# A change to a kernel

A Trainium2 kernel in Tile. Each change is traced through the code before it is run; then its result is given, and at the end why.

## The inputs

From the reference program:

~~~python
D_MODEL = 2048
BATCH = 1
SEQ = 256
DEPTH = 1
DEC_BATCH = 8
DEC_SEQ = 1
PAST_LEN = 2048
PAGE_SIZE = 128
HEAD_DIM = 64
ATT_WIDTH = D_MODEL // 2
N_Q_HEADS = ATT_WIDTH // HEAD_DIM
N_KV_HEADS = 4
GQA_GROUP = N_Q_HEADS // N_KV_HEADS
KV_WIDTH = N_KV_HEADS * HEAD_DIM
RWKV_WIDTH = D_MODEL - ATT_WIDTH
RWKV_HEADS = RWKV_WIDTH // HEAD_DIM
WINDOW = 128
BLOCK = 128
N_BUCKETS = 32
MAX_DISTANCE = 128
DECAY_LORA = 64
AAA_LORA = 64
GATE_LORA = 128
D_FF = 5504
ATT_COLS = ATT_WIDTH + 2 * KV_WIDTH
SHIFT_COLS = 3 * RWKV_WIDTH + DECAY_LORA + AAA_LORA + GATE_LORA
IN_COLS = ATT_COLS + SHIFT_COLS
RMS_EPS = 1e-5
GN_EPS = 64e-5
FFN_RES = 0.5
kernel_name = "hymba_swa_sink_rwkv7_macaron_step"
~~~

The reference program's inputs, by name, type and shape:

~~~text
x_prompt: float32 [1, 256, 2048]
x_sample: float32 [8, 1, 2048]
cache_k: float32 [1, 8, 128, 4, 64]
cache_v: float32 [1, 8, 128, 4, 64]
state_wkv: float32 [1, 8, 16, 64, 64]
state_shift: float32 [1, 8, 3328]
rel_bias: float32 [32, 16]
ffn1_norm: float32 [1, 2048]
ffn1_w_gate: float32 [1, 2048, 5504]
ffn1_w_up: float32 [1, 2048, 5504]
ffn1_w_down: float32 [1, 5504, 2048]
mix_norm: float32 [1, 2048]
w_in: float32 [1, 2048, 4864]
attn_sinks: float32 [1, 16]
shift_mu: float32 [1, 3328]
decay_w0: float32 [1, 1024]
decay_w2: float32 [1, 64, 1024]
aaa_a0: float32 [1, 1024]
aaa_a2: float32 [1, 64, 1024]
gate_g2: float32 [1, 128, 1024]
key_k: float32 [1, 1024]
key_a: float32 [1, 1024]
bonus_r_k: float32 [1, 16, 64]
ln_x_w: float32 [1, 1024]
ln_x_b: float32 [1, 1024]
w_out: float32 [1, 2048, 2048]
ffn2_norm: float32 [1, 2048]
ffn2_w_gate: float32 [1, 2048, 5504]
ffn2_w_up: float32 [1, 2048, 5504]
ffn2_w_down: float32 [1, 5504, 2048]
final_norm: float32 [2048]
~~~

## The kernel

This version passes the check below. Parts that the changes do not touch are left out, as marked.

~~~python
import math
from contextlib import ExitStack, nullcontext
import numpy as np
import concourse.bass as bass
import concourse.tile as tile
from concourse import mybir
F32 = mybir.dt.float32
F32R = mybir.dt.float32r
AF = mybir.ActivationFunctionType
ALU = mybir.AluOpType
AX = mybir.AxisListType
P = 128
NP = 256
NB = 8
T = NP + NB
D = 2048
KD = 16
FF = 5504
NF = 43
NPAIR = 8
NSH = 26
NIN = 38
HALF = (slice(0, 64), slice(64, 128))
PARTS = [8, 7, 7, 7, 7, 7]
BATCH = [2, 2, 2, 2]
CH, NRAW, NHL = 4, 6, 4
NACC, NM = 3, 5
NS, NO, NY, NH, NT, NLD = 38, 8, 8, 40, 18, 6
NWARM = 14
NGM, NKR, NUV, NTT, NBT = 10, 5, 3, 2, 5
NSTEP = 4
DWAIT = (8,8,8,4)
PW = (2, 1, 3, 2, 2)
ALPHA = math.exp(-0.5)
LKV = 26
SEQ = [('b', 0), ('b', 1), ('b', 2), ('b', 3), ('kv', 0), ('kv', 1), ('kv', 2), ('kv', 3), ('q', 0), ('q', 1), ('q', 2), ('q', 3), ('q', 4), ('q', 5), ('q', 6), ('q', 7)]
NSO = (12, 13)
PASS = [[0,1,2,3],[4,5,6,7],[8,9,10,11,12,13,14,15]]
VG1, VGM, VG2, VGF = 0, 16, 32, 48
VMU, VKK, VKA, VA0, VRK, VLW, VLB, VSK, VSD = 64, 90, 98, 106, 114, 122, 130, 138, 154
NVEC = 155
CID, CBO, CCM, CTR, CMK = 0, 128, 256, 384, 512
def body(tc, I, O):
    nc = tc.nc
    V, A, G, TE, SP = nc.vector, nc.scalar, nc.gpsimd, nc.tensor, nc.sync
    cnt = [0]
    def uid(s):
        cnt[0] += 1
        return f"{s}{cnt[0]}"
    def tt(e, out, a, b, op):
        return e.tensor_tensor(out=out, in0=a, in1=b, op=op)
    def stt(out, a, s, b, op0, op1):
        return V.scalar_tensor_tensor(out=out, in0=a, scalar=s, in1=b, op0=op0, op1=op1)
    def ts(e, out, a, s1, op0, s2=None, op1=None):
        k = {} if op1 is None else dict(op1=op1)
        e.tensor_scalar(out=out, in0=a, scalar1=s1, scalar2=s2, op0=op0, **k)
    def act(out, in_, f, **k):
        return A.activation(out=out, in_=in_, func=f, **k)
    def bc(ap, shape):
        return ap.broadcast_to(list(shape))
    def mm(out, lhsT, rhs, start=True, stop=True, **k):
        TE.matmul(out, lhsT, rhs, start=start, stop=stop, **k)
    tasks = []
    def tick(hold=()):
        for g in list(tasks):
            if g not in hold and next(g, tasks) is tasks:
                tasks.remove(g)
    def drain(only, hold=()):
        while any(g in only for g in tasks):
            tick(hold)
    def spawn(g):
        tasks.append(g)
        return g
    def pause(n):
        for _ in range(n):
            yield
    with ExitStack() as ctx:
        cp = ctx.enter_context(tc.tile_pool(name="cp", bufs=1))
        sp = ctx.enter_context(tc.tile_pool(name="sp", bufs=1))
        wp = ctx.enter_context(tc.tile_pool(name="wp", bufs=1))
        pp = ctx.enter_context(tc.tile_pool(name="pp", bufs=1, space=bass.MemoryType.PSUM))
        dp = ctx.enter_context(tc.tile_pool(name="dp", bufs=1, space=bass.MemoryType.DRAM))
        cur = [None]
        def slot(shape=(P, T), dt=F32, tag="s"):
            return sp.tile(list(shape), dt, tag=tag, bufs={"s": NS, "o": NO, "y": NY}[tag], name=uid(tag))
        def tmp(shape=(P, T), dt=F32):
            pool, n = cur[0]
            return pool.tile(list(shape), dt, tag="t", bufs=n, name=uid("t"))
        def acc():
            return pp.tile([P, 512], F32, tag="acc", bufs=NACC, name=uid("acc"))
        def mp():
            return pp.tile([P, 512], F32, tag="m", bufs=NM, name=uid("m"))
        def chunk(src, n, e, ahead=True):
            w = n * P
            with tc.high_priority() if ahead else nullcontext():
                raw = wp.tile([P, CH * P], F32, tag="raw", bufs=NRAW, name=uid("raw"))
                hi = wp.tile([P, CH * P], F32R, tag="hi", bufs=NHL, name=uid("hi"))
                lo = wp.tile([P, CH * P], F32R, tag="lo", bufs=NHL, name=uid("lo"))
                SP.dma_start(raw[:, :w], src)
                A.copy(hi[:, :w], raw[:, :w])
                tt(e, lo[:, :w], raw[:, :w], hi[:, :w].bitcast(F32), ALU.subtract)
            return hi, lo
        def gemm(ps, src, xs, step=None, rng=None, ahead=True):
            n = len(xs)
            for k0 in range(0, n, CH):
                k1 = min(n, k0 + CH)
                if rng and k0 not in rng:
                    continue
                hi, lo = chunk(src[:, k0 * P:k1 * P], k1 - k0, V, ahead)
                for k in range(k0, k1):
                    xh, xl = xs[k]
                    c = slice((k - k0) * P, (k - k0 + 1) * P)
                    mm(ps[:, :T], hi[:, c], xh, k == 0, False)
                    mm(ps[:, :T], hi[:, c], xl, False, False)
                    mm(ps[:, :T], lo[:, c], xh, False, k == n - 1)
                if step:
                    step()
        vec = cp.tile([P, NVEC], F32, name="vec")
        C = cp.tile([P, 640], F32, name="C")
        ss = cp.tile([P, NSH, NB], F32, name="ss")
        ones = cp.tile([P, P], F32, name="ones")
        G.memset(ones, 1.0)
        eps = cp.tile([P, 2], F32, name="eps")
        G.memset(eps[:, 0:1], 1e-5)
        G.memset(eps[:, 1:2], 64e-5)
        act(eps[:, 0:1], eps[:, 0:1], AF.Copy)
        warm = mp()
        for _ in range(NWARM):
            mm(warm[:, :P], ones, ones)
        def vc(i):
            return vec[:, i:i + 1]
        class Norm:
            def __init__(self, col, most=2):
                self.col, self.most, self.xs, self.sums = col, most, [], [[], []]
            def split(self, x, pin=False, tag="s"):
                g = vc(self.col + len(self.xs))
                hi, lo = slot(dt=F32R, tag=tag), slot(dt=F32R, tag=tag)
                keep = tc.keep_in_program_order if pin else lambda i: i
                keep(act(hi, x, AF.Copy, scale=g))
                keep(stt(lo, x, g, hi.bitcast(F32), ALU.mult, ALU.subtract))
                self.xs.append((hi, lo))
            def square(self, x, e=0, pin=False):
                sq = slot(tag="o")
                keep = tc.keep_in_program_order if pin else lambda i: i
                if e:
                    keep(tt(V, sq, x, x, ALU.mult))
                else:
                    keep(act(sq, x, AF.Square))
                self.sums[e].append(sq)
                if len(self.sums[e]) == self.most:
                    a, b, *c = self.sums[e]
                    keep(tt((G, V)[e], b, b, a, ALU.add))
                    self.sums[e] = [b, *c]
            def rstd(self, r):
                ps = mp()
                p = self.sums[0] + self.sums[1]
                for i, q in enumerate(p):
                    mm(ps[:, :T], ones, q, i == 0, i == len(p) - 1)
                act(r, ps[:, :T], AF.Sqrt, scale=1.0 / D, bias=eps[:, 0:1])
                V.reciprocal(r, r)
                return r
        def early(pi):
            keep = tc.keep_in_program_order
            if pi == 1:
                keep(A.dma_start(C, I["cst"]))
                keep(A.dma_start(ss, I["shs"]))
        copies = [(n, c, b) for n, c in (("ks", "ck"), ("vs", "cv")) for b in range(NB)]
        def copy_one():
            n, c, b = copies.pop()
            tc.keep_in_program_order(A.dma_start(O[n][b, 0:127, :], I[c][b, 1:128, :]))
        def ffn(nrm, xr, gu, dn, nxt, load, begin=False, side=None):
            rstd = None
            f0 = 0
            for pi, nf in enumerate(PARTS):
# ... lines 175 to 195 left out
                for f in range(f0 + n0 if first else f0, f0 + nf):
# ... lines 197 to 199 left out
                        def step():
                            for k in [x for _, x in zip(range(2), sq)]:
                                nrm.square(xr[k], k % 2, True)
# ... lines 203 to 217 left out
                    for j, pg, pu in now:
                        E = V if last else G
# ... lines 220 to 239 left out
        def first_ffn(n2):
            n1 = Norm(VG1)
            xr = []
            A.dma_start(vec, I["vec"])
            def load(k0):
                n1.split(xr[k0], k0 >= CH)
            def nxt(o):
                n2.split(xr[o])
                n2.square(xr[o])
                A.dma_start(xsp[o], xr[o])
            with tc.tile_pool(name="f1", bufs=1) as fp:
                cur[0] = (fp, NH)
                for q in range(4):
                    xg = fp.tile([P, 4, T], F32, tag="x", bufs=4, name=uid("x"))
# ... lines 254 to 257 left out
        def dec_state(fp, XD):
            XR = fp.tile([P, 5, 64], F32, name="XR")
# ... lines 260 to 269 left out
            def bj(i):
                return bc(XR[:, i:i + 1, :], shp)
            for k in range(64 // n):
                r = slice(k * n, k * n + n)
                S, t1, t2 = (fp.tile(list(shp), F32, tag="sd", bufs=9, name=uid("sd")) for _ in range(3))
                SP.dma_start(S, I["st"][:, r, :])
                yield
                keep(tt(V, t1, bc(XR[:, 3, r].unsqueeze(2), shp), bj(4), ALU.mult))
                keep(tt(V, S, S, bj(1), ALU.mult))
                keep(tt(V, t2, bc(XR[:, 0, r].unsqueeze(2), shp), bj(2), ALU.mult))
                keep(tt(V, S, S, t2, ALU.subtract))
                keep(tt(V, S, S, t1, ALU.add))
                yield
                SP.dma_start(O["wkvs"][:, r, :], S)
        def mixing(n2, n3, XD):
            with tc.tile_pool(name="mx", bufs=1) as mx:
                cur[0] = (mx, NT)
                return mixing_body(mx, n2, n3, XD)
        def mixing_body(mx, n2, n3, XD):
            def fix(shape, name):
                return mx.tile(list(shape), F32, name=name)
            def ring(shape, tag, bufs):
                return mx.tile(list(shape), F32, tag=tag, bufs=bufs, name=uid(tag))
            def load(src, shape):
                t = ring(shape, "ld", NLD)
                SP.dma_start(t, src)
                return t
            ident, bo, cm = C[:, CID:CID + P], C[:, CBO:CBO + P], C[:, CCM:CCM + P]
            tri, msk = C[:, CTR:CTR + P], C[:, CMK:CMK + P]
            shc = fix((P, NSH, NB + 1), "shc")
            wc = fix((P, NPAIR, 4), "wc")
            tw = fix((65, T), "tw")
            G.memset(tw[64:65, :], 1.0)
            rs = fix((P, T), "rs")
            PJ = [fix((P, 268), f"pj{i}") for i in range(3)]
            for pj in PJ:
                G.memset(pj[:, 0:1], 0.0)
            nmu = fix((P, NSH), "nmu")
            mu = vec[:, VMU:VMU + NSH]
            ts(V, nmu, mu, -1.0, ALU.mult, 1.0, ALU.add)
            tt(V, ss, ss, bc(mu.unsqueeze(2), (P, NSH, NB)), ALU.mult)
            qd = fix((P, 2, NB, 4), "qd")
            nbat = len(BATCH)
            scr = [dp.tile([BATCH[b] * 16, 1024], F32, tag=f"sa{b}", name=f"sa{b}") for b in range(nbat)]
            scr2 = [dp.tile([BATCH[b] * 16, 1024], F32, tag=f"sb{b}", name=f"sb{b}") for b in range(nbat)]
            mixed = [None] * 16
            have = [False]
            def win(t):
                ps = acc()
                gemm(ps, I["win"][t], n2.xs, tick)
                if not have[0]:
                    n2.rstd(rs)
                    have[0] = True
                return ps
            def shifted(t, d):
                ps = win(t)
                pj = PJ[t % 3]
                with tc.high_priority():
                    tt(V, pj[:, 1:1 + T], ps[:, :T], rs, ALU.mult)
                G.tensor_copy(shc[:, t, :], pj[:, NP:NP + NB + 1])
                act(d[:, :NP], pj[:, 0:NP], AF.Copy, scale=vc(VMU + t))
                A.copy(d[:, NP:], ss[:, t, :])
                stt(d, pj[:, 1:1 + T], nmu[:, t:t + 1], d, ALU.mult, ALU.add)
                return d
            la, sgl = fix((P, T), "la"), fix((P, T), "sgl")
            class Batch:
                pass
            def c4(x):
                return x[:, :NP].rearrange("p (c t) -> p c t", c=4)
            def prep(p, bt, k, xrr, xk, xv):
                lw = load(I["lw"][p], (P, 256))
                zp = mp()
                for tb in range(2):
                    mm(zp[:, tb * P:(tb + 1) * P], tw[0:65, tb * P:(tb + 1) * P], lw[0:65, 0:P])
                mm(zp[:, 256:264], lw[0:65, 0:P], tw[0:65, NP:T])
                ap = mp()
                mm(ap[:, :T], lw[:, P:2 * P], la)
                sg, a = tmp(), tmp()
                act(sg, zp[:, :T], AF.Sigmoid)
                act(a, ap[:, :T], AF.Sigmoid, bias=vc(VA0 + p))
                kk, b = tmp(), tmp()
                act(kk, xk, AF.Copy, scale=vc(VKK + p))
                act(b, kk, AF.Square)
# ... lines 353 to 375 left out
                BK, KR = ring((P, 4, 3, 64), "bk", 2), ring((P, 3, 4, 64), "kr", NKR)
# ... lines 377 to 444 left out
                BT = ring((P, 4, P), "BT", NBT)
# ... lines 446 to 451 left out
            def newbatch(i):
                bt = Batch()
                n = BATCH[i]
                bt.i, bt.n, bt.left, bt.p0 = i, n, n, sum(BATCH[:i])
                bt.KR, bt.bv = [None] * n, [None] * n
                bt.Gm = [[None, None] for _ in range(n)]
                bt.BT = [None] * n
                bt.UV = ring((P, 4, n, P), "uv", NUV)
                return bt
            def chain(bt):
# ... lines 462 to 469 left out
                X = ring((ng * nr, 32, 32), "X", 1)
                Y = ring((ng * nr, nj, 32), "Xt", 1)
# ... lines 472 to 475 left out
                TT = ring((P, n * 4, 64), "TT", NTT)
# ... lines 477 to 501 left out
                TN = ring((P, n * 4, 32), "TN", 1)
# ... lines 503 to 528 left out
                W, PT = ring((P, n, 3, 64), "W", 1), ring((P, n, 3, 64), "PT", 1)
                N = ring((P, n, 4, 64), "N", 1)
# ... lines 531 to 573 left out
                S = N[:, :, 0, :]
                for c in range(1, 4):
# ... lines 576 to 590 left out
                    S = Sn
# ... lines 592 to 604 left out
                for k in range(n):
                    p, o = bt.p0 + k, Ys[k]
                    gp = mp()
                    mm(gp[:, :T], g2s[k], sgl)
                    stt(o, o, vc(VLW + p), bt.bv[k], ALU.mult, ALU.add)
                    stt(o, o, vc(VLB + p), gp[:, :T], ALU.add, ALU.mult)
                    mixed[p] = o
                yield
            def gnorm(y):
                yp = mp()
                mm(yp[:, :T], cm, y)
                r = tmp()
                act(r, yp[:, :T], AF.Square)
                yield from pause(PW[3])
                vp = mp()
                mm(vp[:, :T], bo, r)
                act(r, vp[:, :T], AF.Sqrt, scale=1.0 / 64, bias=eps[:, 1:2])
                V.reciprocal(r, r)
                tt(V, y, yp[:, :T], r, ALU.mult)
                yield
            kT, vT, Vt = [None] * 2, [None] * 2, [None] * 2
            kvn = [None] * 2
            def kvtask(w, p, x):
                A.dma_start(O[("kp", "vp")[w]][p], x[:, P:NP])
                yield
                tp = mp()
                TE.transpose(tp[0:8, 256:384], x[:, NP:T], ident)
                if w:
                    for tb in range(2):
                        TE.transpose(tp[:, tb * P:(tb + 1) * P], x[:, tb * P:(tb + 1) * P], ident)
                    Vt[p] = slot((P, 2, P))
                    A.copy(Vt[p], tp[:, :256].rearrange("p (c t) -> p c t", c=2))
                if p == 0:
                    kvn[w] = tmp((8, 256))
                A.copy(kvn[w][:, p * P:(p + 1) * P], tp[0:8, 256:384])
                if p:
                    A.dma_start(O[("ks", "vs")[w]][:, 127, :], kvn[w])
            def softmax(s, mxv, sinks, n):
                nm, sm, es = (ring((P, 2), "st" + x, 6) for x in "abc")
                ts(V, nm[:, :n], mxv[:, :n], -1.0, ALU.mult)
                for j in range(n):
                    act(s[j], s[j], AF.Exp, bias=nm[:, j:j + 1], accum_out=sm[:, j:j + 1])
                act(es[:, :n], nm[:, :n], AF.Exp, bias=sinks)
                tt(V, sm[:, :n], sm[:, :n], es[:, :n], ALU.add)
                V.reciprocal(sm[:, :n], sm[:, :n])
                for j in range(n):
                    ts(V, s[j], s[j], sm[:, j:j + 1], ALU.mult)
            def attend(t, q):
                p = t // 4
                G.tensor_copy(qd[:, p, :, t % 4], q[:, NP:T])
                bs = [load(I["bias"][(2 * p + h) * 4 + t % 4], (P, 256)) for h in range(2)]
                yield
                sc = []
                spp = [mp(), mp()]
                for h in range(2):
                    r = HALF[h]
                    mm(spp[h][:, 0:256], q[r, P:NP], kT[p][r, 0:NP])
                for h in range(2):
                    r = HALF[h]
                    mm(spp[h][:, 256:384], q[r, 0:P], kT[p][r, 0:P])
                for h, sps in enumerate(spp):
                    head = (2 * p + h) * 4 + t % 4
                    s1, s0 = tmp((P, 256)), tmp((P, P))
                    mxv = ring((P, 2), "mxv", 6)
                    for s, a, b, j in ((s1, sps[:, 0:256], bs[h], 0), (s0, sps[:, 256:384], bs[h][:, P:256], 1)):
                        V.tensor_tensor_reduce(out=s, in0=a, in1=b, op0=ALU.add, op1=ALU.max, scale=1.0,
                                               scalar=vc(VSK + head), accum_out=mxv[:, j:j + 1])
                    softmax([s1, s0], mxv, vc(VSK + head), 2)
                    sc.append((s1, s0))
                    yield
                yield from pause(PW[4])
                pt = []
                for s1, s0 in sc:
                    tp = mp()
                    TE.transpose(tp[:, 0:P], s0, ident)
                    TE.transpose(tp[:, P:2 * P], s1[:, 0:P], ident)
                    TE.transpose(tp[:, 2 * P:3 * P], s1[:, P:256], ident)
                    pa, pb = tmp((P, 256)), tmp((P, P))
                    A.copy(pa, tp[:, 0:256])
                    V.tensor_copy(pb, tp[:, 256:384])
                    pt.append((pa, pb))
                    yield
                op = mp()
                for h in range(2):
                    mm(op[HALF[h], 0:256], Vt[p][:, 0, HALF[h]], pt[h][0], True, False)
                for h in range(2):
                    mm(op[HALF[h], P:256], Vt[p][:, 1, HALF[h]], pt[h][1], False, True)
                A.copy(q[:, :NP], op[:, :NP])
                mixed[8 + t] = q
            def dec_attend(att):
                yield
                qb = tmp((P, 2, NB, 2, 4))
                G.memset(qb, 0.0)
                for h in range(2):
                    r = HALF[h]
                    G.tensor_copy(qb[r, :, :, h, :], qd[r])
                yield
                sps = mp()
                sv = sps[:, :P].rearrange("p (h x) -> p h x", h=2)
                for p in range(2):
                    for b in range(0, NB, 2):
                        kc = load(I["kc"][p, b // 2], (P, 2, P))
                        for j in range(2):
                            c0 = p * 32 + (b + j) * 4
                            mm(sv[:, :, c0:c0 + 4], kc[:, j, :], qb[:, p, b + j])
                st = tmp((P, P))
                A.copy(st, sps[:, :P])
                pr = tmp((P, 2, NB, 4))
                for p in range(2):
                    tt(G, pr[:, p], qd[:, p], bc(kT[p][:, NP:T].unsqueeze(2), (P, NB, 4)), ALU.mult)
                yield
                s2 = mp()
                TE.transpose(s2[:, 0:P], st, ident)
                for h in range(2):
                    r = HALF[h]
                    mm(s2[r, P:P + 1], pr[r], ones[r, 0:1])
                bd = load(I["bd"], (P, 129))
                s = tmp((P, 129))
                mxv = ring((P, 2), "mxv", 6)
                V.tensor_tensor_reduce(out=s, in0=s2[:, 0:129], in1=bd, op0=ALU.add, op1=ALU.max, scale=1.0,
                                       scalar=vc(VSD), accum_out=mxv[:, 0:1])
                softmax([s], mxv, vc(VSD), 1)
                dg = tmp((P, P))
                ts(V, dg, ident, s[:, P:P + 1], ALU.mult)
                yield
                tp = mp()
                TE.transpose(tp[:, 0:P], s[:, 0:P], ident)
                pt = tmp((P, P))
                A.copy(pt, tp[:, 0:P])
                pn = mp()
                for h in range(2):
                    r = HALF[h]
                    mm(pn[r, 0:64], ones[:, 0:64], dg[:, r])
                od = tmp((P, 2, NB, 4))
                for p in range(2):
                    tt(V, od[:, p], pn[:, p * 32:p * 32 + 32].rearrange("p (b i) -> p b i", i=4),
                       bc(vT[p][:, NP:T].unsqueeze(2), (P, NB, 4)), ALU.mult)
                yield
                op = mp()
                ov, pv = (x[:, :P].rearrange("p (h x) -> p h x", h=2) for x in (op, pt))
                for b in range(NB):
                    vcache = load(I["cv"][b], (P, 256))
                    for p in range(2):
                        c0 = p * 32 + b * 4
                        mm(ov[:, :, c0:c0 + 4], vcache[:, p * P:(p + 1) * P], pv[:, :, c0:c0 + 4])
                of = od.rearrange("p a b i -> p (a b i)")
                for h in range(2):
                    r = HALF[h]
                    tt(V, of[r], ov[r, h, :], of[r], ALU.add)
                while any(g in tasks for g in att):
                    yield
                for t in range(8):
                    G.tensor_copy(mixed[8 + t][:, NP:T], od[:, t // 4, :, t % 4])
            shifted(0, la)
            act(tw[0:64, :], la[0:64, :], AF.Tanh)
            shifted(1, sgl)
            act(sgl, sgl, AF.Sigmoid)
            bat, att, bts = [], [], []
            for kind, i in SEQ:
                if kind == "b":
                    bt = newbatch(i)
                    for k in range(BATCH[i]):
                        p = bt.p0 + k
                        x = [shifted(2 + 3 * p + j, tmp()) for j in range(3)]
                        spawn(prep(p, bt, k, *x))
                    bat.append(spawn(chain(bt)))
                    bts.append(bt)
                    if len(bat) == len(BATCH):
                        A.dma_start(O["sh"], shc)
                elif kind == "kv":
                    w, p = i // 2, i % 2
                    ps = win(LKV + i)
                    x = slot()
                    (kT, vT)[w][p] = x
                    with tc.high_priority():
                        tt(V, x, ps[:, :T], rs, ALU.mult)
                    spawn(kvtask(w, p, x))
                else:
                    ps = win(LKV + 4 + i)
                    q = slot(tag="o")
                    with tc.high_priority():
                        stt(q, ps[:, :T], 0.125, rs, ALU.mult, ALU.mult)
                    att.append(spawn(attend(i, q)))
                    if len(att) == 8:
                        att.append(spawn(dec_attend(list(att))))
            n2.xs = None
            xr = [slot() for _ in range(KD)]
            for o in range(KD):
                SP.dma_start(xr[o], xsp[o])
            def split(i):
                hi, lo = slot(dt=F32R), slot(dt=F32R)
                A.copy(hi, mixed[i])
                tt((G, V)[i % 2], lo, mixed[i], hi.bitcast(F32), ALU.subtract)
                mixed[i] = (hi, lo)
            def need(ks):
                return [g for i, g in enumerate(bat) if any(k // 2 == i for k in ks)] + (att if max(ks) > 7 else [])
            k0 = 0
            for pi, ks in enumerate(PASS):
                drain(need(ks))
                with tc.high_priority():
                    for k in ks:
                        split(k)
                for o in range(KD):
                    ps = acc()
                    gemm(ps, I["wout"][o, :, k0 * P:(k0 + len(ks)) * P], [mixed[k] for k in ks], tick)
                    with tc.high_priority():
                        tt(V, xr[o], ps[:, :T], xr[o], ALU.add)
                    if pi == len(PASS) - 1 and o < CH:
                        n3.split(xr[o], tag="y")
                for k in ks:
                    mixed[k] = None
                k0 += len(ks)
            return xr
        def second_ffn(n3, xr, XD):
            fin = Norm(VGF, 3)
            def load(k):
                if k >= CH:
                    n3.split(xr[k], True, "o" if k in NSO else "s")
            with tc.tile_pool(name="f2", bufs=1) as fp:
                cur[0] = (fp, NH)
                ys = [fp.tile([P, 4, T], F32, tag="y", bufs=4, name=uid("y")) for _ in range(4)]
                rt = fp.tile([88, 8], F32, name="rt")
                def nxt(o):
                    fin.square(xr[o])
                    if o == 0:
                        act(rt[:, 7:8], fin.sums[0][0][0:88, 0:1], AF.Sqrt)
                    act(ys[o // 4][:, o % 4], xr[o], AF.Copy, scale=vc(VGF + o))
                side = dec_state(fp, XD)
                ffn(n3, xr, I["gu2"], I["dn2"], nxt, load, False, side)
                assert next(side, side) is side
                p = fin.sums[0]
                sm, rp, hot = [mp(), mp()], mp(), mp()
                for m, q in zip(sm, p):
                    for j in range(3):
                        mm(m[0:88, j:j + 1], q[:, j * 88:j * 88 + 88], ones[:, 0:1])
                for _ in range(5):
                    mm(hot[:, :P], ones, p[1][:, :P])
# ... lines 842 to 851 left out
        xsp = [dp.tile([P, T], F32, tag=f"xsp{o}", name=f"xsp{o}") for o in range(KD)]
        n2, n3 = Norm(VGM), Norm(VG2)
        first_ffn(n2)
        with tc.tile_pool(name="dx", bufs=1) as dx:
            XD = dx.tile([P, 8, NPAIR, NB], F32, name="XD")
            second_ffn(n3, mixing(n2, n3, XD), XD)
OUTS = dict(yT=(P, KD, T), kp=(2, P, P), vp=(2, P, P), ks=(NB, P, 256), vs=(NB, P, 256),
            wkvp=(NPAIR, P, 64), wkvs=(P, 64, 64), sh=(P, NSH, NB + 1))
def _sources():
    att, o = 1536, []
    t = lambda s: np.arange(s, s + P)
    o += [t(att + 3072), t(att + 3200)]
    for p in range(8):
        o += [t(att + j * 1024 + p * P) for j in range(3)]
    o += [t(1024), t(1152), t(1280), t(1408)]
    for q in range(8):
        o.append(_qcols(q))
    return np.concatenate(o)
def _qcols(t):
    p, i = t // 4, t % 4
    return np.concatenate([np.arange(h * 64, h * 64 + 64) for h in (8 * p + i, 8 * p + 4 + i)])
def _buckets():
    n = np.arange(0, 129)
    large = 16 + (np.log(np.maximum(n, 1) / 16.0) / math.log(8.0) * 16).astype(np.int64)
    return np.where(n < 16, n, np.minimum(large, 31))
def layout(i):
    c = np.ascontiguousarray
    f4 = np.float32
    a = {"xT": c(np.concatenate([i["x_prompt"][0].T, i["x_sample"][:, 0].T], 1).reshape(KD, P, T).transpose(1, 0, 2))}
    for n in (1, 2):
        f = lambda w: w.reshape(KD, P, NF, P).transpose(2, 1, 0, 3).reshape(NF, P, D)
        a[f"gu{n}"] = c(np.stack([f(i[f"ffn{n}_w_gate"][0]), f(i[f"ffn{n}_w_up"][0])], 1))
        a[f"dn{n}"] = c(i[f"ffn{n}_w_down"][0].reshape(NF, P, KD, P).transpose(2, 1, 0, 3).reshape(KD, P, FF))
    cols = _sources()
    a["win"] = c(i["w_in"][0][:, cols].reshape(KD, P, NIN, P).transpose(2, 1, 0, 3).reshape(NIN, P, D))
    rows = np.concatenate([1024 + k * P + np.arange(P) if k < 8 else _qcols(k - 8) for ks in PASS for k in ks])
    a["wout"] = c(i["w_out"][0][rows].reshape(KD, P, KD, P).transpose(2, 1, 0, 3).reshape(KD, P, D))
    v = lambda x: x.reshape(-1, P).T
    sc = cols[:NSH * P] - 1536
    heads = np.array([(2 * p + h) * 4 + j for h in range(2) for p in range(2) for b in range(NB) for j in range(4)])
    a["vec"] = c(np.concatenate([
        v(i["ffn1_norm"][0]), v(i["mix_norm"][0]), v(i["ffn2_norm"][0]), v(i["final_norm"]),
        v(i["shift_mu"][0][sc]), v(i["key_k"][0]), v(i["key_a"][0]), v(i["aaa_a0"][0]),
        v(i["bonus_r_k"][0].reshape(-1)), v(i["ln_x_w"][0]), v(i["ln_x_b"][0]),
        np.broadcast_to(i["attn_sinks"][0], (P, 16)), i["attn_sinks"][0][heads][:, None]], 1))
    e64 = np.kron(np.eye(2), np.ones((64, 64)))
    s, t = np.arange(64)[:, None], np.arange(64)[None, :]
    m = np.concatenate([s < t, s <= t], 1)
    a["cst"] = c(np.concatenate([np.eye(P), e64, np.eye(P) - e64 / 64, np.kron(np.eye(2), s <= t),
                                 np.concatenate([m, m], 0)], 1).astype(f4))
    a["shs"] = c(i["state_shift"][0][:, sc].reshape(NB, NSH, P).transpose(2, 1, 0))
    lw = np.zeros((8, P, 256), f4)
    lw[:, :64, :P] = i["decay_w2"][0].reshape(64, 8, P).transpose(1, 0, 2)
    lw[:, 64, :P] = i["decay_w0"][0].reshape(8, P)
    lw[:, 64:, P:] = i["aaa_a2"][0].reshape(64, 8, P).transpose(1, 0, 2)
    a["lw"] = lw
    a["g2"] = c(i["gate_g2"][0].reshape(P, 8, P).transpose(1, 0, 2))
    bk = _buckets()
    dist = P + np.arange(P)[:, None] - np.arange(2 * P)[None, :]
    ok = (dist >= 0) & (dist <= P)
    rb = i["rel_bias"][bk[np.clip(dist, 0, P)]].transpose(2, 0, 1)
    a["bias"] = c(np.where(ok[None], rb, f4(-1e30)))
    a["bd"] = c(i["rel_bias"][bk[P - np.arange(129)]].T[heads])
    ck, cv = i["cache_k"][0], i["cache_v"][0]
    a["ck"], a["cv"] = c(ck.reshape(NB, P, 256)), c(cv.reshape(NB, P, 256))
    a["kc"] = c(ck.reshape(4, 2, P, 2, P).transpose(3, 0, 4, 1, 2))
    a["sT"] = c(i["state_wkv"][0].reshape(NB, 8, 2, 64, 64).transpose(1, 2, 4, 0, 3).reshape(8, P, NB, 64))
    a["st"] = c(i["state_wkv"][0].reshape(NB, 8, 2, 64, 64).transpose(2, 1, 0, 3, 4).reshape(P, 64, 64))
    return a
def unlay(o):
    y = o["yT"].transpose(2, 1, 0).reshape(T, D)
    kv = lambda x: np.ascontiguousarray(x.reshape(2, 2, 64, P).transpose(3, 0, 1, 2)).reshape(1, 1, P, 4, 64)
    wp = o["wkvp"].reshape(16, 64, 64).transpose(0, 2, 1)[None, None]
    ws = o["wkvs"].reshape(2, 8, NB, 64, 64).transpose(2, 1, 0, 3, 4).reshape(1, NB, 16, 64, 64)
    sh = np.empty((9, NSH * P), np.float32)
    sh[:, _sources()[:NSH * P] - 1536] = o["sh"].transpose(2, 1, 0).reshape(9, NSH * P)
    c = np.ascontiguousarray
    return (c(y[None, :NP]), c(y[NP:, None]), kv(o["kp"]), kv(o["vp"]), c(wp), c(sh[None, None, 0]),
            c(o["ks"].reshape(1, NB, P, 4, 64)), c(o["vs"].reshape(1, NB, P, 4, 64)), c(ws), c(sh[None, 1:]))
def kernel(**inputs):
    import concourse.bacc as bacc
    from concourse.bass_utils import run_bass_kernel_spmd
    arrays = layout({k: np.asarray(v) for k, v in inputs.items()})
    nc = bacc.Bacc("TRN2", target_bir_lowering=False, num_devices=1)
    I = {k: nc.dram_tensor("in_" + k, v.shape, mybir.dt.from_np(v.dtype), kind="ExternalInput").ap()
         for k, v in arrays.items()}
    O = {k: nc.dram_tensor("out_" + k, s, F32, kind="ExternalOutput").ap() for k, s in OUTS.items()}
    with tile.TileContext(nc, schedule_with_timeline_sim=True) as tc:
        body(tc, I, O)
    r = run_bass_kernel_spmd(nc, [{"in_" + k: v for k, v in arrays.items()}], core_ids=[0])
    return unlay({k: np.asarray(r.results[0]["out_" + k]) for k in OUTS})
~~~

## The check

Each version is built for the chip and then run in the instruction-level simulator with its race detector on. The run must end, and the outputs must be finite and agree with the reference within bounds. A version can fail by a data race, a semaphore race, a deadlock, NaN or inf, wrong values, a read of memory that it has not written, or a refusal by the build. The simulator fills memory that was never written with NaN and refuses most reads of bytes that still belong to an earlier tile. Tile gives a tile its slot at its first write; tiles of one tag take their slots in the order in which the code first writes them, while other ready work may be reordered; a deadlock over slots is found when the kernel is built.

## Change 1, to the kernel above

~~~diff
--- before.py
+++ after.py
@@ -26,7 +26,7 @@
 CH, NRAW, NHL = 4, 6, 4
 NACC, NM = 3, 5
 NS, NO, NY, NH, NT, NLD = 38, 8, 8, 40, 18, 6
-NWARM = 14
+WARM = (512,) * 6 + (384,) * 6 + (264,) * 8 + (256,) * 8 + (192,) * 8 + (128,) * 8
 NGM, NKR, NUV, NTT, NBT = 10, 5, 3, 2, 5
 NSTEP = 4
 DWAIT = (8,8,8,4)
@@ -35,10 +35,10 @@
 LKV = 26
 SEQ = [('b', 0), ('b', 1), ('b', 2), ('b', 3), ('kv', 0), ('kv', 1), ('kv', 2), ('kv', 3), ('q', 0), ('q', 1), ('q', 2), ('q', 3), ('q', 4), ('q', 5), ('q', 6), ('q', 7)]
 NSO = (12, 13)
-PASS = [[0,1,2,3],[4,5,6,7],[8,9,10,11,12,13,14,15]]
+PASS = [[0,1,2,3,8,9,10,11],[4,5,6,7],[12,13,14,15]]
 VG1, VGM, VG2, VGF = 0, 16, 32, 48
 VMU, VKK, VKA, VA0, VRK, VLW, VLB, VSK, VSD = 64, 90, 98, 106, 114, 122, 130, 138, 154
-NVEC = 155
+NVEC = 156
 CID, CBO, CCM, CTR, CMK = 0, 128, 256, 384, 512
 def body(tc, I, O):
     nc = tc.nc
@@ -124,9 +124,11 @@
         G.memset(eps[:, 0:1], 1e-5)
         G.memset(eps[:, 1:2], 64e-5)
         act(eps[:, 0:1], eps[:, 0:1], AF.Copy)
+        wr = cp.tile([P, 512], F32R, name="wr")
+        G.memset(wr, 1.0)
         warm = mp()
-        for _ in range(NWARM):
-            mm(warm[:, :P], ones, ones)
+        for n in WARM:
+            mm(warm[:, :n], wr[:, :P], wr[:, :n])
         def vc(i):
             return vec[:, i:i + 1]
         class Norm:
@@ -308,7 +310,6 @@
             mu = vec[:, VMU:VMU + NSH]
             ts(V, nmu, mu, -1.0, ALU.mult, 1.0, ALU.add)
             tt(V, ss, ss, bc(mu.unsqueeze(2), (P, NSH, NB)), ALU.mult)
-            qd = fix((P, 2, NB, 4), "qd")
             nbat = len(BATCH)
             scr = [dp.tile([BATCH[b] * 16, 1024], F32, tag=f"sa{b}", name=f"sa{b}") for b in range(nbat)]
             scr2 = [dp.tile([BATCH[b] * 16, 1024], F32, tag=f"sb{b}", name=f"sb{b}") for b in range(nbat)]
@@ -639,6 +640,9 @@
                 A.copy(kvn[w][:, p * P:(p + 1) * P], tp[0:8, 256:384])
                 if p:
                     A.dma_start(O[("ks", "vs")[w]][:, 127, :], kvn[w])
+                    if w:
+                        A.dma_start(vnd, kvn[w])
+                        dec_load(0)
             def softmax(s, mxv, sinks, n):
                 nm, sm, es = (ring((P, 2), "st" + x, 6) for x in "abc")
                 ts(V, nm[:, :n], mxv[:, :n], -1.0, ALU.mult)
@@ -651,7 +655,6 @@
                     ts(V, s[j], s[j], sm[:, j:j + 1], ALU.mult)
             def attend(t, q):
                 p = t // 4
-                G.tensor_copy(qd[:, p, :, t % 4], q[:, NP:T])
                 bs = [load(I["bias"][(2 * p + h) * 4 + t % 4], (P, 256)) for h in range(2)]
                 yield
                 sc = []
@@ -691,75 +694,69 @@
                     mm(op[HALF[h], P:256], Vt[p][:, 1, HALF[h]], pt[h][1], False, True)
                 A.copy(q[:, :NP], op[:, :NP])
                 mixed[8 + t] = q
-            def dec_attend(att):
-                yield
-                qb = tmp((P, 2, NB, 2, 4))
+            vnd = dp.tile([NB, 256], F32, tag="vnd", name="vnd")
+            dk, dv, db, vr = [None] * 2, [None] * 2, [None] * 2, [None] * 2
+            def dec_load(p):
+                dk[p], dv[p] = ring((P, NB, 129), "dk", 1), ring((P, NB, P), "dv", 1)
+                db[p], vr[p] = ring((P, 129), "db", 1), ring((P, 2, P), "vr", 1)
+                SP.dma_start(dk[p][:, :, 0:P], I["kc"][p])
+                SP.dma_start(dv[p], I["cw"][p])
+                SP.dma_start(db[p], I["bd"][p])
+                G.tensor_copy(dk[p][:, :, P], kT[p][:, NP:T])
+                src = vnd.rearrange("(s g) d -> g s d", s=2)
+                for g in range(4):
+                    SP.dma_start(vr[p][g * 32:g * 32 + 32],
+                                 bc(src[g:g + 1, :, p * P:(p + 1) * P], (32, 2, P)))
+            def dec_attend(p, qs):
+                qb = ring((P, NB, 32), "qb", 1)
                 G.memset(qb, 0.0)
-                for h in range(2):
-                    r = HALF[h]
-                    G.tensor_copy(qb[r, :, :, h, :], qd[r])
+                for i, q in enumerate(qs):
+                    for h in range(2):
+                        G.tensor_copy(qb[HALF[h], :, h * 4 + i], q[HALF[h], NP:T])
+                yield
                 yield
                 sps = mp()
-                sv = sps[:, :P].rearrange("p (h x) -> p h x", h=2)
-                for p in range(2):
-                    for b in range(0, NB, 2):
-                        kc = load(I["kc"][p, b // 2], (P, 2, P))
-                        for j in range(2):
-                            c0 = p * 32 + (b + j) * 4
-                            mm(sv[:, :, c0:c0 + 4], kc[:, j, :], qb[:, p, b + j])
-                st = tmp((P, P))
-                A.copy(st, sps[:, :P])
-                pr = tmp((P, 2, NB, 4))
-                for p in range(2):
-                    tt(G, pr[:, p], qd[:, p], bc(kT[p][:, NP:T].unsqueeze(2), (P, NB, 4)), ALU.mult)
-                yield
-                s2 = mp()
-                TE.transpose(s2[:, 0:P], st, ident)
-                for h in range(2):
-                    r = HALF[h]
-                    mm(s2[r, P:P + 1], pr[r], ones[r, 0:1])
-                bd = load(I["bd"], (P, 129))
-                s = tmp((P, 129))
+                for b in range(NB):
+                    g, x = b % 4 * 32, b // 4 * 129
+                    mm(sps[g:g + 32, x:x + 129], qb[:, b], dk[p][:, b])
+                s = ring((P, 2, 129), "ds", 1)
                 mxv = ring((P, 2), "mxv", 6)
-                V.tensor_tensor_reduce(out=s, in0=s2[:, 0:129], in1=bd, op0=ALU.add, op1=ALU.max, scale=1.0,
-                                       scalar=vc(VSD), accum_out=mxv[:, 0:1])
-                softmax([s], mxv, vc(VSD), 1)
-                dg = tmp((P, P))
-                ts(V, dg, ident, s[:, P:P + 1], ALU.mult)
+                for j in range(2):
+                    V.tensor_tensor_reduce(out=s[:, j], in0=sps[:, j * 129:j * 129 + 129], in1=db[p], op0=ALU.add,
+                                           op1=ALU.max, scale=1.0, scalar=vc(VSD + p), accum_out=mxv[:, j:j + 1])
+                softmax([s[:, 0], s[:, 1]], mxv, vc(VSD + p), 2)
+                yield
                 yield
                 tp = mp()
-                TE.transpose(tp[:, 0:P], s[:, 0:P], ident)
-                pt = tmp((P, P))
-                A.copy(pt, tp[:, 0:P])
-                pn = mp()
-                for h in range(2):
-                    r = HALF[h]
-                    mm(pn[r, 0:64], ones[:, 0:64], dg[:, r])
-                od = tmp((P, 2, NB, 4))
-                for p in range(2):
-                    tt(V, od[:, p], pn[:, p * 32:p * 32 + 32].rearrange("p (b i) -> p b i", i=4),
-                       bc(vT[p][:, NP:T].unsqueeze(2), (P, NB, 4)), ALU.mult)
+                for j in range(2):
+                    TE.transpose(tp[:, j * P:(j + 1) * P], s[:, j, 0:P], ident)
+                pt = tmp((P, 2, P))
+                A.copy(pt, tp[:, 0:2 * P].rearrange("p (s x) -> p s x", s=2))
                 yield
                 op = mp()
-                ov, pv = (x[:, :P].rearrange("p (h x) -> p h x", h=2) for x in (op, pt))
                 for b in range(NB):
-                    vcache = load(I["cv"][b], (P, 256))
-                    for p in range(2):
-                        c0 = p * 32 + b * 4
-                        mm(ov[:, :, c0:c0 + 4], vcache[:, p * P:(p + 1) * P], pv[:, :, c0:c0 + 4])
-                of = od.rearrange("p a b i -> p (a b i)")
-                for h in range(2):
-                    r = HALF[h]
-                    tt(V, of[r], ov[r, h, :], of[r], ALU.add)
-                while any(g in tasks for g in att):
-                    yield
-                for t in range(8):
-                    G.tensor_copy(mixed[8 + t][:, NP:T], od[:, t // 4, :, t % 4])
+                    g, j = b % 4 * 32, b // 4
+                    mm(op[g:g + 32, j * P:(j + 1) * P], pt[:, j, g:g + 32], dv[p][:, b])
+                oa = tmp((P, 2, P))
+                for j in range(2):
+                    stt(oa[:, j], vr[p][:, j], s[:, j, P:P + 1], op[:, j * P:(j + 1) * P], ALU.mult, ALU.add)
+                yield
+                tq = mp()
+                for j in range(2):
+                    TE.transpose(tq[:, j * P:(j + 1) * P], oa[:, j], ident)
+                tv = tq[:, :2 * P].rearrange("p (b x) -> p x b", b=NB)
+                od = ring((P, 4, NB), "od", 1)
+                for h in range(2):
+                    A.copy(od[HALF[h]], tv[HALF[h], h * 4:h * 4 + 4, :])
+                for i, q in enumerate(qs):
+                    G.tensor_copy(q[:, NP:T], od[:, i])
+                if p == 0:
+                    dec_load(1)
             shifted(0, la)
             act(tw[0:64, :], la[0:64, :], AF.Tanh)
             shifted(1, sgl)
             act(sgl, sgl, AF.Sigmoid)
-            bat, att, bts = [], [], []
+            bat, att, bts, qs = [], [], [], []
             for kind, i in SEQ:
                 if kind == "b":
                     bt = newbatch(i)
@@ -784,9 +781,13 @@
                     q = slot(tag="o")
                     with tc.high_priority():
                         stt(q, ps[:, :T], 0.125, rs, ALU.mult, ALU.mult)
-                    att.append(spawn(attend(i, q)))
-                    if len(att) == 8:
-                        att.append(spawn(dec_attend(list(att))))
+                    qs.append(q)
+                    att.append([spawn(attend(i, q))])
+                    if i % 4 == 3:
+                        p = i // 4
+                        d = spawn(dec_attend(p, qs[4 * p:]))
+                        for a in att[4 * p:]:
+                            a.append(d)
             n2.xs = None
             xr = [slot() for _ in range(KD)]
             for o in range(KD):
@@ -797,7 +798,7 @@
                 tt((G, V)[i % 2], lo, mixed[i], hi.bitcast(F32), ALU.subtract)
                 mixed[i] = (hi, lo)
             def need(ks):
-                return [g for i, g in enumerate(bat) if any(k // 2 == i for k in ks)] + (att if max(ks) > 7 else [])
+                return [bat[k // 2] for k in ks if k < 8] + [g for k in ks if k > 7 for g in att[k - 8]]
             k0 = 0
             for pi, ks in enumerate(PASS):
                 drain(need(ks))
@@ -888,12 +889,12 @@
     a["wout"] = c(i["w_out"][0][rows].reshape(KD, P, KD, P).transpose(2, 1, 0, 3).reshape(KD, P, D))
     v = lambda x: x.reshape(-1, P).T
     sc = cols[:NSH * P] - 1536
-    heads = np.array([(2 * p + h) * 4 + j for h in range(2) for p in range(2) for b in range(NB) for j in range(4)])
+    heads = np.array([[(2 * p + min(x // 4, 1)) * 4 + x % 4 for g in range(4) for x in range(32)] for p in range(2)])
     a["vec"] = c(np.concatenate([
         v(i["ffn1_norm"][0]), v(i["mix_norm"][0]), v(i["ffn2_norm"][0]), v(i["final_norm"]),
         v(i["shift_mu"][0][sc]), v(i["key_k"][0]), v(i["key_a"][0]), v(i["aaa_a0"][0]),
         v(i["bonus_r_k"][0].reshape(-1)), v(i["ln_x_w"][0]), v(i["ln_x_b"][0]),
-        np.broadcast_to(i["attn_sinks"][0], (P, 16)), i["attn_sinks"][0][heads][:, None]], 1))
+        np.broadcast_to(i["attn_sinks"][0], (P, 16)), i["attn_sinks"][0][heads].T], 1))
     e64 = np.kron(np.eye(2), np.ones((64, 64)))
     s, t = np.arange(64)[:, None], np.arange(64)[None, :]
     m = np.concatenate([s < t, s <= t], 1)
@@ -914,7 +915,8 @@
     a["bd"] = c(i["rel_bias"][bk[P - np.arange(129)]].T[heads])
     ck, cv = i["cache_k"][0], i["cache_v"][0]
     a["ck"], a["cv"] = c(ck.reshape(NB, P, 256)), c(cv.reshape(NB, P, 256))
-    a["kc"] = c(ck.reshape(4, 2, P, 2, P).transpose(3, 0, 4, 1, 2))
+    a["kc"] = c(ck.reshape(NB, P, 2, P).transpose(2, 3, 0, 1))
+    a["cw"] = c(cv.reshape(NB, P, 2, P).transpose(2, 1, 0, 3))
     a["sT"] = c(i["state_wkv"][0].reshape(NB, 8, 2, 64, 64).transpose(1, 2, 4, 0, 3).reshape(8, P, NB, 64))
     a["st"] = c(i["state_wkv"][0].reshape(NB, 8, 2, 64, 64).transpose(2, 1, 0, 3, 4).reshape(P, 64, 64))
     return a
~~~

### Trace

1. The hunks, in order.
- `NWARM` gives way to the tuple `WARM`, 44 widths from 512 down to 128.
- `PASS` becomes `[[0,1,2,3,8,9,10,11],[4,5,6,7],[12,13,14,15]]`, and `NVEC` becomes 156.
- `wr` is a new F32R tile [P,512] in `cp`, with a memset and new warm-up matmuls.
- `qd` and its copies go.
- `kvtask` gains a DMA into `vnd` (DRAM, [8,256]) and `dec_load(0)`.
- `dec_load` is new, with tags `dk`, `dv`, `db`, `vr` of one buffer each.
- `dec_attend(p, qs)` is rewritten, with tags `qb`, `ds`, `od`, four `mp()` tiles and two `tmp()` tiles.
- The `SEQ` loop spawns it at i=3 and i=7; `att` becomes a list of lists and `need` follows.
- `layout` changes `heads`, the sink columns, `bd` and `kc`, and adds `cw`.

2. Warm-up. `mm(warm[:, :n], wr[:, :P], wr[:, :n])` has n at most 512, one bank of fp32. Each call has start and stop set, and `warm` has no printed reader. `G.memset(wr, 1.0)` covers all 512 columns before the first read. 1.0 is exact at any rounding. What remains is whether the builder's memset takes the F32R type, on which the Trainium skill is silent.

3. `vec` width: 64 norm columns, 26 of mu, 6×8=48, 16 sinks: 154. `i["attn_sinks"][0][heads].T` is [128,2], giving 156. `VSD + p` is 154 or 155. `heads` tops out at (2+1)*4+3=15. `bd` becomes [2,128,129]. All indices are in range.

4. Names and their first assignment. `dec_load(0)` runs inside `kvtask(1,1)`. By then `kT[0]` and `kT[1]` were set at kv 0 and 1, and `vnd` was assigned before any task ran. `kvn[1]` has columns 0:128 from task (1,0), spawned earlier, and 128:256 from (1,1) itself. Is `dk[1]` still None when `dec_attend(1)` starts? `dec_attend(0)` has six yields, so seven advances; between q3 and q7 four gemms tick four times each, 16 advances. `dec_load(1)` has run by then.

5. Key side. `kc` is [pair, dim, batch, pos], so `dk[p][:, :, 0:P]` receives [128,8,128]; `G.tensor_copy(dk[p][:, :, P], kT[p][:, NP:T])` fills column 128 for eight batches. Thus `dk[p][:, b]` of width 129 is fully written.

6. Query side. `qb` is zeroed, then `qb[HALF[h], :, h * 4 + i]` takes q's eight decode columns. For b=0 the output is `sps[0:32, 0:129]`; b=3 gives rows 96:128; b=4 gives rows 0:32, columns 129:258; b=7 rows 96:128, columns 129:258. All 128 rows by 258 columns are written.
Does the second start in a quadrant spoil the first? The Trainium skill's PSUM page says the flag clears bits over bank by quadrant and leaves the data, and nothing accumulates here. Output starts of 0/32/64/96 are legal column tiles by the TensorE page, and the different column tiles may share a bank.

7. Softmax. Row g*32+x belongs to head (2p+h)*4+i for x=h*4+i below 8. Rows with x≥8 have zero query, so score equals bias, which is finite. `mxv` has both columns written and seeded with the sink. `softmax` scales all 129 columns. The one PSUM input is `sps`. No NaN arises.

8. Value side. `cw` is [pair, pos, batch, dim]. `pt[:, j, g:g+32]` is [pos, 32 rows] and `dv[p][:, b]` is [pos,128], so `op[g:g+32, j*P:(j+1)*P]` is right for b=4j+g.
For the new token, "(s g) d -> g s d" with s=2 gives b=4s+g, the same split; `bc(src[g:g+1, ...], (32, 2, P))` fills 32 rows of `vr`. The source repeats, which the DMA page allows. The read of `vnd` follows the write, and Tile tracks a DRAM tile as it does `xsp`. `stt(oa[:, j], ...)` has one PSUM input.

9. Back to q. `tq` column is j*128+g*32+x = b*32+x. `rearrange("p (b x) -> p x b", b=NB)` gives x=32, and `tv[HALF[h], h * 4:h * 4 + 4, :]` is [64,4,8], matching `od[HALF[h]]`. `q[:, NP:T]` takes [128,8]. The cross-half products are dropped. `attend` writes only `q[:, :NP]`, so the columns are disjoint, and `qb` was copied earlier.

10. Waits removed with the old block. The old task ended on `while any(g in tasks for g in att)` before writing `mixed`. Now `need` returns `att[k - 8]`, holding both `attend` and its `dec_attend`, so `split(8..11)` follows the decode write of p=0, and 12..15 that of p=1. `bat[k // 2]` covers k below 8. `wout` rows are ordered by `PASS`, and `k0` steps 0, 8, 12 in agreement.

11. Slots of tag "s", with `NS` 38. During the projections: 32 for `n2.xs` plus 6 for kT, vT, Vt, exactly 38. In the first pass: 16 `xr`, 16 for eight hi/lo pairs, and at most 6 still held by pair 1 or both: at most 38 again. Could this stick? Every `n2.xs` is last read by q7's gemm, written before the `xr` loads, so 32 slots come back without needing a later one. The next pass's eight slots wait for gemms that precede them. Tag "y" takes the eight tiles of n3's four splits in the last pass, after mixed 0..7 were split. No cycle shows, though allocations in the unprinted chain lines cannot be counted.

12. Rings of one buffer. `dec_load(1)` is written after the last read of `dk[0]`, `dv[0]`, `db[0]`, `vr[0]`. `qb`, `ds`, `od` of p=1 come after those of p=0 are consumed. Each `mp()` in `dec_attend` is filled and read within one advance, so five "m" slots suffice for it. `tmp((P, 2, P))` is 1024 bytes, under the 1056 of a plain `tmp()`; `pt` and `oa` are the only two, fewer than the old seven.

13. Space. Growth is `dk` 4128, `dv` 4096, `db` 516, `vr` 1024, `qb` 1024, `ds` 1032, `od` 128, `wr` 2048 and 4 for `vec`, less 256 for `qd`: 13744 bytes per partition. The printed old tiles come to about 185 KiB if "ld" holds 1024 bytes and "Xt" 4096; the Gm ring and others lie in left-out lines. The total cannot be formed, so refusal for space stays an open risk.

14. Weighing. Layout, indices, masks, ordering and slot counts close. The riskiest new access is the matmul read of `dk[p][:, b]` at column 128, closed by `G.tensor_copy(dk[p][:, :, P], kT[p][:, NP:T])`. What is left is space in the mixing pool, then a slot deadlock at 38 of 38. The forecast is a pass.

Verdict before the run: it passes the check (chance of passing: 71 in 100).

### Result

The version was refused by the build.

~~~text
AssertionError: memset: ap has dtype dt.float32r, which MEMSET cannot write (the compiler back end fails NEFF generation with NCC_IXCG864, an ISA check); memset a float32 bitcast of the access pattern instead, ap.bitcast(dt.float32), which fills it with the constant's float32 bits (a float32r matmul truncates the low 12 mantissa bits of whatever the tile holds)
  line 942, in kernel: body(tc, I, O)
  line 128, in body: G.memset(wr, 1.0)
~~~

## Trying a fix

Step 2 of the trace left this point open: whether the builder's memset takes the F32R type. The message answers it for line 128, `G.memset(wr, 1.0)`: MEMSET cannot write float32r. The repair can fill the same bytes through `wr.bitcast(F32)`; 1.0 has no low mantissa bits to lose.

~~~diff
--- before.py
+++ after.py
@@ -126,5 +126,5 @@
         act(eps[:, 0:1], eps[:, 0:1], AF.Copy)
         wr = cp.tile([P, 512], F32R, name="wr")
-        G.memset(wr, 1.0)
+        G.memset(wr[:, :].bitcast(F32), 1.0)
         warm = mp()
         for n in WARM:
~~~

The memset now writes float32 through a bitcast view, the form the message names, and the matmuls still read `wr` as float32r. No other printed memset writes an F32R tile. The build stopped at line 128, so everything later is untested: about 13.7 KB more per partition, "s" slots at 38 of 38, and the new partial-row matmuls into `sps` and `op`. Those risks weigh more than the patched line. Chance of passing: 70 in 100.

The patched version was refused by the build.

~~~text
ValueError: Not enough space for pool "mx" with 128.71875 kb per partition, max_allocated=0 in MemoryType.SB. There was 115.6875 kb per partition left
  Pool allocated at kernel.py:287
  line 942, in kernel: body(tc, I, O)
  line 77, in body: with ExitStack() as ctx:
~~~

### A second try, on top of the first

The float32r refusal is gone; it hid a space fault, the open risk of step 13. Pool "mx" needs 128.71875 kb and 115.6875 kb were left: 13344 bytes short. In "mx" the change adds, with 32-byte padding, `dk` 4128, `dv` 4096, `db` 544, `vr` 1024, `qb` 1024, `ds` 1056 and `od` 128, less 256 for `qd`; `wr` in `cp` takes 2048 more. The two-step `dec_load` prefetch sets it off. A repair must free 13344 bytes. Sending the four loads through the existing "ld" ring frees 9792, with the new key's score taken straight from `kT`; `wr` in a "hi" slot frees 2048. One "raw" buffer less frees 2048; in the printed lines each is read inside `chunk`, so this adds no slot cycle.

~~~diff
--- before.py
+++ after.py
@@ -24,5 +24,5 @@
 PARTS = [8, 7, 7, 7, 7, 7]
 BATCH = [2, 2, 2, 2]
-CH, NRAW, NHL = 4, 6, 4
+CH, NRAW, NHL = 4, 5, 4
 NACC, NM = 3, 5
 NS, NO, NY, NH, NT, NLD = 38, 8, 8, 40, 18, 6
@@ -125,5 +125,5 @@
         G.memset(eps[:, 1:2], 64e-5)
         act(eps[:, 0:1], eps[:, 0:1], AF.Copy)
-        wr = cp.tile([P, 512], F32R, name="wr")
+        wr = wp.tile([P, CH * P], F32R, tag="hi", bufs=NHL, name="wr")
         G.memset(wr[:, :].bitcast(F32), 1.0)
         warm = mp()
@@ -643,5 +643,4 @@
                     if w:
                         A.dma_start(vnd, kvn[w])
-                        dec_load(0)
             def softmax(s, mxv, sinks, n):
                 nm, sm, es = (ring((P, 2), "st" + x, 6) for x in "abc")
@@ -696,16 +695,4 @@
                 mixed[8 + t] = q
             vnd = dp.tile([NB, 256], F32, tag="vnd", name="vnd")
-            dk, dv, db, vr = [None] * 2, [None] * 2, [None] * 2, [None] * 2
-            def dec_load(p):
-                dk[p], dv[p] = ring((P, NB, 129), "dk", 1), ring((P, NB, P), "dv", 1)
-                db[p], vr[p] = ring((P, 129), "db", 1), ring((P, 2, P), "vr", 1)
-                SP.dma_start(dk[p][:, :, 0:P], I["kc"][p])
-                SP.dma_start(dv[p], I["cw"][p])
-                SP.dma_start(db[p], I["bd"][p])
-                G.tensor_copy(dk[p][:, :, P], kT[p][:, NP:T])
-                src = vnd.rearrange("(s g) d -> g s d", s=2)
-                for g in range(4):
-                    SP.dma_start(vr[p][g * 32:g * 32 + 32],
-                                 bc(src[g:g + 1, :, p * P:(p + 1) * P], (32, 2, P)))
             def dec_attend(p, qs):
                 qb = ring((P, NB, 32), "qb", 1)
@@ -718,10 +705,14 @@
                 sps = mp()
                 for b in range(NB):
+                    if b % 2 == 0:
+                        kc = load(I["kc"][p, :, b:b + 2], (P, 2, P))
                     g, x = b % 4 * 32, b // 4 * 129
-                    mm(sps[g:g + 32, x:x + 129], qb[:, b], dk[p][:, b])
+                    mm(sps[g:g + 32, x:x + P], qb[:, b], kc[:, b % 2])
+                    mm(sps[g:g + 32, x + P:x + P + 1], qb[:, b], kT[p][:, NP + b:NP + b + 1])
+                db = load(I["bd"][p], (P, 129))
                 s = ring((P, 2, 129), "ds", 1)
                 mxv = ring((P, 2), "mxv", 6)
                 for j in range(2):
-                    V.tensor_tensor_reduce(out=s[:, j], in0=sps[:, j * 129:j * 129 + 129], in1=db[p], op0=ALU.add,
+                    V.tensor_tensor_reduce(out=s[:, j], in0=sps[:, j * 129:j * 129 + 129], in1=db, op0=ALU.add,
                                            op1=ALU.max, scale=1.0, scalar=vc(VSD + p), accum_out=mxv[:, j:j + 1])
                 softmax([s[:, 0], s[:, 1]], mxv, vc(VSD + p), 2)
@@ -736,9 +727,16 @@
                 op = mp()
                 for b in range(NB):
+                    if b % 2 == 0:
+                        dv = load(I["cw"][p, :, b:b + 2], (P, 2, P))
                     g, j = b % 4 * 32, b // 4
-                    mm(op[g:g + 32, j * P:(j + 1) * P], pt[:, j, g:g + 32], dv[p][:, b])
+                    mm(op[g:g + 32, j * P:(j + 1) * P], pt[:, j, g:g + 32], dv[:, b % 2])
+                vr = ring((P, 2, P), "ld", NLD)
+                src = vnd.rearrange("(s g) d -> g s d", s=2)
+                for g in range(4):
+                    SP.dma_start(vr[g * 32:g * 32 + 32],
+                                 bc(src[g:g + 1, :, p * P:(p + 1) * P], (32, 2, P)))
                 oa = tmp((P, 2, P))
                 for j in range(2):
-                    stt(oa[:, j], vr[p][:, j], s[:, j, P:P + 1], op[:, j * P:(j + 1) * P], ALU.mult, ALU.add)
+                    stt(oa[:, j], vr[:, j], s[:, j, P:P + 1], op[:, j * P:(j + 1) * P], ALU.mult, ALU.add)
                 yield
                 tq = mp()
@@ -751,6 +749,4 @@
                 for i, q in enumerate(qs):
                     G.tensor_copy(q[:, NP:T], od[:, i])
-                if p == 0:
-                    dec_load(1)
             shifted(0, la)
             act(tw[0:64, :], la[0:64, :], AF.Tanh)
~~~

Pool "mx" falls to 119.15625 kb, and 4096 bytes freed before it leave 119.6875 kb, so it fits with 544 bytes over. Each new "ld" tile is consumed within the advance that loads it, one at a time, beside two bias tiles and whatever the left-out chain lines hold of six. That count, the untested one-column score matmuls and the "s" slots at 38 of 38 are the remaining risks; a pass is likelier than not. Chance of passing: 74 in 100.

The patched version passed the check.

The run confirms that both refusals are gone and the outputs agree; it is the simulator's result, since the patched version was not run on a chip. The patch cures both faults. It gives up the early `dec_load` prefetch and one of six "raw" buffers. The "ld" count rests on a guess about the left-out chain lines, and that `raw` is read only inside `chunk` was seen in printed lines alone. Of all the hunks, only the memset bitcast of the first try was run by itself; those of the last patch were run together. The second try says that the `dec_load` prefetch sets the space fault off, which is too narrow. Undoing the 13344 bytes of shortfall from 13792 bytes of growth leaves a margin of 448, so `wr` alone at 2048, or `qb`, `ds` and `od` less `qd` at 1952, would have overrun it as well.

## Why change 1 failed

Two rules decide the case. The first comes from the message alone: a memset may not write a float32r access pattern, though it may write a float32 bitcast of it. The builder asserts this at the call, before any schedule, value or slot count exists. Before the change, the printed memsets took F32 tiles, and the float32r tiles `hi` and `lo` were filled by copies and arithmetic. The bitcast leaves the same 1.0 in `wr`.

The second rule is that a pool must fit in what the pools still open leave of a partition, and that a tag takes its `bufs` times its largest tile, padded to 32 bytes, for the pool's whole life. Padded, the change grows SBUF by 13792 bytes, `wr` included; `vec` adds none, because 155 and 156 columns both pad to 640. The shortfall of 13344 shows that the kernel before had only 448 bytes to spare in "mx". That margin was its whole protection. The last patch frees 13888 bytes, which leaves 544.

On a chip. The build refuses this version, so no program exists and nothing reaches a chip.

The trace in hindsight. Step 2 reached the right line and raised the right question, "whether the builder's memset takes the F32R type", then left it open. Step 14 dropped it altogether: "What is left is space in the mixing pool, then a slot deadlock at 38 of 38." It should have been ranked first there, because the line runs before the later changes inside `body`; only the constants and the changes in `layout` are evaluated earlier.

The printed code gave a warning short of proof: a memset on a float32r tile was a new pairing of instruction and dtype.

Step 13 was right to keep space open, and the first try's run showed it to be a fault in its own right. Its 13744 bytes are the unpadded sum; with padding the growth is 13792. The total could not be formed from printed lines, but growth of that size against an unknown margin deserved more weight than a chance of 71 allowed. The slot counts of step 11 met no objection once the patched version was built and run.

To carry over. When a change puts a memset on a float32r tile, check that the memset may write that dtype. If nothing printed closes such a question, carry it into the verdict as an open build risk. Do the same for a pool's growth when the space left is unknown: one refusal can hide the next.
